# A change to a kernel

A Trainium2 kernel in Tile. Each change is traced through the code before it is run; then its result is given, and at the end why.

## The inputs

From the reference program:

~~~python
D_MODEL = 1024
BATCH = 1
SEQ = 1024
DEPTH = 1
ATTN_WIDTH = 512
N_HEADS = 8
HEAD_DIM = 64
N_KV_GROUPS = 2
HEADS_PER_GROUP = N_HEADS // N_KV_GROUPS
KV_WIDTH = N_KV_GROUPS * HEAD_DIM
CMP_LEN = 32
CMP_STRIDE = 16
CMP_HIDDEN = 256
SEL_BLOCK = 64
SEL_TOPN = 16
WINDOW = 512
Q_BLOCK = 64
N_BRANCH = 3
ROPE_THETA = 10000.0
SSM_WIDTH = D_MODEL - ATTN_WIDTH
SSM_GROUP = 16
SSM_GROUPS = SSM_WIDTH // SSM_GROUP
SSM_STATE = 64
SSM_CHUNK = 128
DT_MIN = 1e-3
DT_MAX = 1e-1
EPS = 1e-6
IN_WIDTH = ATTN_WIDTH + 6 * KV_WIDTH + ATTN_WIDTH + N_BRANCH * N_HEADS + 2 * SSM_WIDTH
kernel_name = "hymba_nsa_s5_hybrid"
~~~

The reference program's inputs, by name, type and shape:

~~~text
x: float32 [1, 1024, 1024]
c: float32 [1, 1024]
w_ada: float32 [1, 1024, 3072]
b_ada: float32 [1, 3072]
norm_g: float32 [1, 1024]
w_in: float32 [1, 1024, 2840]
q_norm_g: float32 [1, 64]
k_cmp_norm_g: float32 [1, 64]
k_slc_norm_g: float32 [1, 64]
k_win_norm_g: float32 [1, 64]
cmp_pos_k: float32 [1, 32, 64]
cmp_pos_v: float32 [1, 32, 64]
cmp_w1_k: float32 [1, 2048, 256]
cmp_w2_k: float32 [1, 256, 64]
cmp_w1_v: float32 [1, 2048, 256]
cmp_w2_v: float32 [1, 256, 64]
ssm_a_re: float32 [1, 32, 64]
ssm_a_im: float32 [1, 32, 64]
ssm_log_dt: float32 [1, 32]
ssm_b_re: float32 [1, 32, 64, 16]
ssm_b_im: float32 [1, 32, 64, 16]
ssm_c_re: float32 [1, 32, 16, 64]
ssm_c_im: float32 [1, 32, 16, 64]
ssm_d: float32 [1, 512]
glu_w: float32 [1, 512, 512]
glu_b: float32 [1, 512]
w_out: float32 [1, 1024, 1024]
~~~

## The kernel

This version passes the check below. Parts that the changes do not touch are left out, as marked.

~~~python
import math
from contextlib import ExitStack
import numpy as np
import concourse.bass as bass
import concourse.tile as tile
from concourse import mybir
from concourse._compat import with_exitstack
F32 = mybir.dt.float32
F32R = mybir.dt.float32r
BF = mybir.dt.bfloat16
F16 = mybir.dt.float16
I32 = mybir.dt.int32
AF = mybir.ActivationFunctionType
OP = mybir.AluOpType
AX = mybir.AxisListType
T = 1024
D = 1024
NT = 8
EPS = 1e-6
NEG = -1.0e30
P15 = 32768.0
N4, N2 = 15, 9
O_Q, O_KC, O_VC, O_KV, O_ZA, O_G, O_U, O_ZS = 0, 512, 640, 768, 1280, 1792, 1816, 2328
def f32(ap):
    return ap.bitcast(F32)
@with_exitstack
def hymba(ctx: ExitStack, tc: tile.TileContext, t, out, dbg=None):
# ... lines 28 to 30 left out
    const = ctx.enter_context(tc.tile_pool(name="const", bufs=1))
    work = ctx.enter_context(tc.tile_pool(name="work", bufs=2))
    ps = ctx.enter_context(tc.tile_pool(name="ps", bufs=2, space=bass.MemoryType.PSUM))
    dram = ctx.enter_context(tc.tile_pool(name="dram", bufs=1, space=bass.MemoryType.DRAM))
    pools = {}
    def open_pool(name, bufs, side):
        pools[name] = g = tc.tile_pool(name=name, bufs=bufs, side=side, reuse_waits="tile")
        return g.__enter__()
    def close_pool(name):
        pools.pop(name).__exit__(None, None, None)
    def w4(shape, dt, name):
        return work.tile(shape, dt, name=name, tag="w4", bufs=N4)
    def w2(shape, dt, name):
        return work.tile(shape, dt, name=name, tag="w2", bufs=N2)
    def ws(shape, dt, name, bufs=2):
        return work.tile(shape, dt, name=name, bufs=bufs)
    def pss(name):
        return ps.tile([128, 1024], F32, name=name, tag="S")
    def pmm(name):
        return ps.tile([128, 512], F32, name=name, tag="mm")
    def ppv(name):
        return ps.tile([128, 512], F32, name=name, tag="pv")
    def dma(o, i):
        sp.dma_start(o, i)
    def load(name, shape, src, dt=F32):
        x = const.tile(shape, dt, name=name)
        dma(x[:], src)
        return x
    def stt(o, a, s, b, o0, o1, **kw):
        dve.scalar_tensor_tensor(out=o, in0=a, scalar=s, in1=b, op0=o0, op1=o1, **kw)
    def tt(e, o, a, b, op):
        e.tensor_tensor(out=o, in0=a, in1=b, op=op)
    def ts(e, o, a, s1, s2, o0, o1=None):
        if o1 is None:
            e.tensor_scalar(o, a, s1, None, op0=o0)
        else:
            e.tensor_scalar(o, a, s1, s2, op0=o0, op1=o1)
    def rsqrt(y, v, n):
        r = ws([128, 16], F32, "rsq")[:, :n]
        ts(dve, y.bitcast(I32), v.bitcast(I32), -0.5, 1597463007.0, OP.mult, OP.add)
        for _ in range(3):
            stt(r, y, -0.5, y, OP.mult, OP.mult)
            tt(dve, r, r, v, OP.mult)
            stt(y, r, 1.5, y, OP.add, OP.mult)
    def halves(k):
        return slice(512 * k, 512 * k + 512)
    xr = t["x"].rearrange("(a p) d -> p a d", p=128)
    hp = open_pool("hp", 1, "left")
    xp = open_pool("xp", 1, "right")
    xt = [xp.tile([128, 4, 1024], F32, name=f"x{i}") for i in range(2)]
    cb = w4([128, 1024], F32, "cb")
    dma(cb[:], t["c"].partition_broadcast(128))
    for i in range(4):
        dma(xt[0][:, i, :], xr[:, i, :])
    ident = load("ident", [128, 128], t["ident"])
    bada = load("bada", [128, 24], t["b_ada"])
    ng = load("ng", [128, 8], t["norm_g"])
    winr = t["w_in"].rearrange("(k p) n -> p k n", p=128)
    def split_w(hi, lo, raw, low_on):
        act.copy(hi, raw)
        tt(low_on, lo, raw, f32(hi), OP.subtract)
    sc = w4([128, 1024], F32, "sc")
    act.activation(sc[:], cb[:], AF.Tanh, scale=0.5)
    stt(sc[:], sc[:], 1.0, cb[:], OP.add, OP.mult)
    macc = const.tile([128, 24], F32, name="macc")
    mod = const.tile([128, 24], F32, name="mod")
    scr = w4([128, 1024], F32, "scr")
    def mod_chunk(j):
        w = w4([128, 1024], F32, "wada")
        dma(w[:], t["w_adaT"][j * 128:(j + 1) * 128, :])
        stt(scr[:], w[:], 1.0, sc[:], OP.mult, OP.mult, accum_out=macc[:, j:j + 1])
    ss = const.tile([128, NT], F32, name="ss")
    rstd = const.tile([128, NT], F32, name="rstd")
    def x_norm(hf):
        for i in range(4 * hf, 4 * hf + 4):
            sq = w4([128, 1024], F32, "sq")
            act.activation(sq[:], xt[hf][:, i % 4, :], AF.Square, accum_out=ss[:, i:i + 1])
        v_ = ws([128, 16], F32, "vtmp")
        hs = slice(4 * hf, 4 * hf + 4)
        ts(dve, v_[:, :4], ss[:, hs], 1.0 / D, EPS, OP.mult, OP.add)
        rsqrt(rstd[:, hs], v_[:, :4], 4)
        for i in range(4 * hf, 4 * hf + 4):
            xi = xt[hf][:, i % 4, :]
            if i % 2:
                act.activation(xi, xi, AF.Copy, scale=rstd[:, i:i + 1])
            else:
                ts(dve, xi, xi, rstd[:, i:i + 1], None, OP.mult)
    hhi = [hp.tile([128, 4, 1024], F32R, name=f"hhi{i}") for i in range(2)]
    hlo = [hp.tile([128, 4, 1024], F32R, name=f"hlo{i}") for i in range(2)]
    def H(k, lo=False):
        return (hlo if lo else hhi)[k // 4][:, k % 4, :]
    gs = const.tile([128, 8], F32, name="gs")
    sh = const.tile([128, 8], F32, name="sh")
    def mods(k):
        mod_chunk(8 + k)
        mod_chunk(k)
        stt(mod[:, k:k + 1], macc[:, 8 + k:9 + k], 0.5, bada[:, 8 + k:9 + k], OP.mult, OP.add)
        stt(gs[:, k:k + 1], mod[:, k:k + 1], 1.0, ng[:, k:k + 1], OP.add, OP.mult)
        stt(sh[:, k:k + 1], macc[:, k:k + 1], 0.5, bada[:, k:k + 1], OP.mult, OP.add)
    def h_chunk(k, half, low_on):
        p = pmm("ptr")
        for i in range(4):
            pe.transpose(p[:, i * 128:(i + 1) * 128], xt[half][:, i, k * 128:(k + 1) * 128], ident[:])
        hf = w2([128, 512], F32, "hf")
        act.activation(hf[:], p[:], AF.Identity, scale=gs[:, k:k + 1], bias=sh[:, k:k + 1])
        dve.tensor_copy(H(k)[:, halves(half)], hf[:])
        tt(low_on, H(k, True)[:, halves(half)], hf[:], f32(H(k)[:, halves(half)]), OP.subtract)
    class TProj:
        def __init__(s, off, tiles):
            s.off, s.tiles = off, tiles
            s.w = {}
        def weights(s, k):
            raw = w2([128, 512], F32, "wraw")
            w = w4([128, 2, 512], F32R, "wsp")
            dma(raw[:], winr[:, k, s.off:s.off + 512])
            split_w(w[:, 0, :], w[:, 1, :], raw[:], pool)
            s.w[k] = w
        def mms(s, k):
            if k == 0:
                s.p = [pss("ptp") for _ in range(2)]
            w = s.w.pop(k)
            for n, i in enumerate(s.tiles):
                p = s.p[n // 2][:, halves(n % 2)]
                tsl = slice(i * 128, (i + 1) * 128)
                pe.matmul(p, H(k)[:, tsl], w[:, 0, :], start=k == 0, stop=False)
                pe.matmul(p, H(k)[:, tsl], w[:, 1, :], start=False, stop=False)
                pe.matmul(p, H(k, True)[:, tsl], w[:, 0, :], start=False, stop=k == 7)
    cw = {}
    def c_weights(off):
        raw = w4([128, 8, 128], F32, "wr1")
        hi = w4([128, 8, 128], F32R, "wh1")
        lo = w4([128, 8, 128], F32R, "wl1")
        dma(raw[:], winr[:, :, off:off + 128])
        split_w(hi[:], lo[:], raw[:], dve)
        cw[off] = hi, lo
    def c_proj(off, evac):
        hi, lo = cw.pop(off)
        for half in range(2):
            p = pmm("pcp")
            for k in range(8):
                for w, l in ((hi, False), (lo, False), (hi, True)):
                    pe.matmul(p[:], w[:, k, :], H(k, l)[:, halves(half)], start=(k == 0 and w is hi and not l),
                              stop=(k == 7 and l))
            evac(p, half)
    def tables():
        global_ = {}
        cs = w4([128, 2, 512], F32, "cs")
        dma(cs[:, 0, :], t["cos"].rearrange("p a d -> p (a d)"))
        dma(cs[:, 1, :], t["sin"].rearrange("p a d -> p (a d)"))
        c3 = cs[:, 0, :].rearrange("p (a d) -> p a d", d=64)
        s3 = cs[:, 1, :].rearrange("p (a d) -> p a d", d=64)
        g = const.tile([128, 7, 64], F32, name="gains")
        dma(g[:].rearrange("p a d -> p (a d)"), t["gains"].partition_broadcast(128))
        gb = lambda k: g[:, k, None, :].to_broadcast([128, 8, 64])
        C = w4([128, 8, 2, 64], F32, "tabC")
        S = w4([128, 8, 2, 64], F32, "tabS")
        for b in range(2):
            tt(pool, C[:, :, b, :], c3, gb(2 + 2 * b), OP.mult)
            tt(pool, S[:, :, b, :], s3, gb(3 + 2 * b), OP.mult)
        Cq = const.tile([128, 8, 64], F32, name="Cq")
        Sq = const.tile([128, 8, 64], F32, name="Sq")
        tt(pool, Cq[:], c3, gb(0), OP.mult)
        tt(pool, Sq[:], s3, gb(1), OP.mult)
        return C, S, Cq, Sq, g
    def head_rstd(r1, p, n):
        sqh = w4([128, 16, 64], F32, "sqh")
        act.activation(sqh[:, :n, :], p, AF.Square)
        s1 = ws([128, 16], F32, "s1")
        dve.tensor_reduce(out=s1[:, :n], in_=sqh[:, :n, :], axis=AX.X, op=OP.add)
        ts(dve, s1[:, :n], s1[:, :n], 1.0 / 64, EPS, OP.mult, OP.add)
        rsqrt(r1, s1[:, :n], n)
    def rope(o, a, C, S, m, n):
        b = w2([128, m, n, 64], F32, "ropeb")
        c = w2([128, m, n, 64], F32, "ropec")
        bc = lambda x: x[:, :, None, :].to_broadcast([128, m, n, x.shape[-1]])
        tt(dve, b[:, :, :, 0:32], a[:, :, :, 32:64], bc(S[:, :, 0:32]), OP.mult)
        tt(dve, b[:, :, :, 32:64], a[:, :, :, 0:32], bc(S[:, :, 32:64]), OP.mult)
        tt(dve, c[:], a, bc(C), OP.mult)
        f = lambda x: x[:].rearrange("p m n d -> p (m n) d")
        for k in range(2):
            tt(pool, o[:, :, k, :], f(c), f(b), OP.add)
    V = const.tile([128, 8, 4, 192], BF, name="V")
    kTd = dram.tile([128, 4, 1024], F32, name="kTd")
    def split3(dst, src, tmp):
        act.copy(dst[:, :, 0:64], src)
        tt(dve, tmp, src, dst[:, :, 0:64], OP.subtract)
        act.copy(dst[:, :, 64:128], tmp)
        tt(pool, dst[:, :, 128:192], tmp, dst[:, :, 64:128], OP.subtract)
    def kv_post(p, i):
        pr = p[:].rearrange("p (t b s g d) -> p (t b) s g d", t=2, b=2, s=2, g=2)
        kk = w2([128, 4, 2, 64], F32, "kk")
        act.copy(kk[:], pr[:, :, 0])
        for j in range(2):
            vt = w2([128, 4, 64], F32, "vt")
            pj = p[:, halves(j)].rearrange("p (b s g d) -> p b s g d", b=2, s=2, g=2)
            for b in range(2):
                split3(V[:, i + j, 2 * b:2 * b + 2], pj[:, b, 1], vt[:, 2 * b:2 * b + 2])
        k8 = kk[:].rearrange("p m g d -> p (m g) d")
        r1 = ws([128, 16], F32, "r1")
        head_rstd(r1[:, :8], k8, 8)
        tt(dve, k8, k8, r1[:, :8, None].to_broadcast([128, 8, 64]), OP.mult)
        kr = w4([128, 8, 2, 64], F32, "kr")
        C, S = tabs[0], tabs[1]
        rope(kr[:], kk[:], C[:, i:i + 2].rearrange("p t b d -> p (t b) d"),
             S[:, i:i + 2].rearrange("p t b d -> p (t b) d"), 4, 2)
        def part2():
            kh = w4([128, 4, 256], F32R, "kh")
            for j in range(2):
                pt = ppv("pkt")
                for b in range(4):
                    pe.transpose(pt[:, b * 128:(b + 1) * 128], kr[:, 4 * j + b].rearrange("p a d -> p (a d)"), ident[:])
                pt4 = pt[:].rearrange("p (b t) -> p b t", b=4)
                ks = kh[:, :, 128 * j:128 * j + 128]
                act.copy(ks, pt4)
                tt(dve, ks[64:128], pt4[64:128], f32(ks[64:128]), OP.subtract)
            dma(kTd[:, :, i * 128:i * 128 + 256], f32(kh[:]))
        return part2
    qd = [dram.tile([128, 2, 512], F32, name=f"qd{i}") for i in range(4)]
    def q_post(p, i):
        r1 = ws([128, 16], F32, "r1")
        p3 = p[:].rearrange("p (h d) -> p h d", d=64)
        head_rstd(r1[:], p3, 16)
        qn = w4([128, 16, 64], F32, "qn")
        tt(dve, qn[:], p3, r1[:, :, None].to_broadcast([128, 16, 64]), OP.mult)
        dma(qd[i // 2][:].rearrange("p a d -> p (a d)"), qn[:].rearrange("p h d -> p (h d)"))
    gcol = const.tile([128, 8, 24], F32, name="gcol")
    def gates():
        raw = w4([128, 8, 24], F32, "graw")
        w = w4([128, 8, 48], F32R, "gw")
        dma(raw[:], winr[:, :, O_G:O_G + 24])
        split_w(w[:, :, 0:24], w[:, :, 24:48], raw[:], pool)
        gsb = w4([128, 1024], F32, "gsb")
        for half in range(2):
            p = pmm("pg")
            for k in range(8):
                for l in (False, True):
                    pe.matmul(p[:48, :], w[:, k, :], H(k, l)[:, halves(half)], start=(k == 0 and not l),
                              stop=(k == 7 and l))
            act.copy(gsb[:48, halves(half)], p[:48, :])
        def part2():
            pt = ppv("pgt")
            for i in range(NT):
                pe.transpose(pt[:, i * 48:(i + 1) * 48], gsb[:48, i * 128:(i + 1) * 128], ident[:48, :48])
            p3 = pt[:, :384].rearrange("p (a c) -> p a c", c=48)
            act.copy(gcol[:], p3[:, :, 0:24])
            tt(dve, gcol[:], p3[:, :, 24:48], gcol[:], OP.add)
            act.activation(gcol[:], gcol[:], AF.Tanh, scale=0.5)
            ts(dve, gcol[:], gcol[:], 0.5 * P15, 0.5 * P15, OP.mult, OP.add)
        return part2
    cnt = [0]
    def sm(n=16):
        cnt[0] += 1
        return work.tile([128, 16], F32, name=f"sm{cnt[0]}", tag="sm", bufs=24)[:, :n]
    MAG = 12582912.0
# ... lines 285 to 303 left out
    def exp_full(o, x):
        n1, n2, q = exp_parts(x)
        stt(o, q, 1.0, n1, OP.add, OP.mult)
        tt(dve, o, o, n2, OP.mult)
        return n1, n2, q
    def reduce_2pi(o, x):
        k = sm()
        ts(dve, k, x, 0.15915494309189535, MAG, OP.mult, OP.add)
        ts(dve, k, k, MAG, None, OP.subtract)
        stt(o, k, -6.28125, x, OP.mult, OP.add)
        stt(o, k, -1.9350051879882812e-3, o, OP.mult, OP.add)
        stt(o, k, -3.0199159819567e-7, o, OP.mult, OP.add)
# ... lines 316 to 336 left out
    def cmul(ore, oim, ar, ai, br, bi, t1, t2, e=dve):
        tt(e, t1, ar, br, OP.mult)
        tt(e, t2, ai, bi, OP.mult)
        tt(e, ore, t1, t2, OP.subtract)
        tt(e, t1, ar, bi, OP.mult)
        tt(e, t2, ai, br, OP.mult)
        tt(e, oim, t1, t2, OP.add)
    v3 = lambda x, a, b: x[:, :a * b].rearrange("p (a b) -> p a b", b=b)
    par = {}
    def s5_params():
        sp_ = const.tile([128, 3, 16], F32, name="s5p")
        raw = w2([128, 512], F32, "s5b")
        bc = w4([128, 1024], F32, "s5c")
        dma(sp_[:], t["s5_a"])
        dma(raw[:], t["s5_bc"][:, 0:2, :].rearrange("p a n -> p (a n)"))
        dma(bc[:, 0:512], t["s5_bc"][:, 2:4, :].rearrange("p a n -> p (a n)"))
        ts(pool, bc[:, 256:512], bc[:, 256:512], -1.0, 0.0, OP.mult, OP.add)
        are, aim, ldt = sp_[:, 0, :], sp_[:, 1, :], sp_[:, 2, :]
        r3 = lambda x: x.rearrange("p (r c) -> p r c", c=16)
        bre, bim, cre, cim, bbr, bbi = (r3(x) for x in (raw[:, 0:256], raw[:, 256:512], bc[:, 0:256], bc[:, 256:512],
                                                        bc[:, 512:768], bc[:, 768:1024]))
        P = ws([128, 2, 16, 9], F32, "s5P", 1)[:]
        x_ = ws([128, 12, 16], F32, "s5x", 1)
        dt, xre, th, thr, rho1, sn, cs_, shf, emx, r8, s8, c8 = (x_[:, k, :] for k in range(12))
        exp_full(dt, ldt)
        tt(dve, xre, are, dt, OP.mult)
        tt(dve, th, aim, dt, OP.mult)
        reduce_2pi(thr, th)
        n1, n2, q = exp_full(rho1, xre)
        tn = sm()
        tt(dve, tn, n1, n2, OP.mult)
        tt(dve, emx, q, tn, OP.mult)
        stt(emx, tn, -1.0, emx, OP.add, OP.add)
        sincos(sn, cs_, shf, thr)
        dve.memset(P[:, 0, :, 0:1], 1.0)
        dve.memset(P[:, 1, :, 0:1], 0.0)
        tt(dve, P[:, 0, :, 1], rho1, cs_, OP.mult)
        tt(dve, P[:, 1, :, 1], rho1, sn, OP.mult)
        w1, w2_, w3 = sm(), sm(), sm()
        tt(dve, w1, shf, shf, OP.mult)
        tt(dve, w1, w1, rho1, OP.mult)
        stt(w1, w1, -2.0, emx, OP.mult, OP.add)
        tt(dve, w2_, are, are, OP.mult)
        tt(dve, w3, aim, aim, OP.mult)
        tt(dve, w2_, w2_, w3, OP.add)
        d4, d5, d6, lre, lim, fre, fim = (sm() for _ in range(7))
        dve.reciprocal(d4, w2_)
        tt(dve, lre, are, d4, OP.mult)
        stt(lim, aim, -1.0, d4, OP.mult, OP.mult)
        cmul(fre, fim, w1, P[:, 1, :, 1], lre, lim, d5, d6)
        ta, tb = w2([128, 512], F32, "ta"), w2([128, 512], F32, "tb")
        cmul(bbr, bbi, fre[:, :, None].to_broadcast([128, 16, 16]), fim[:, :, None].to_broadcast([128, 16, 16]),
             bre, bim, v3(ta, 16, 16), v3(tb, 16, 16))
        for a, lo_, hi_ in ((1, 2, 3), (2, 3, 5), (4, 5, 9)):
            n = hi_ - lo_
            cmul(P[:, 0, :, lo_:hi_], P[:, 1, :, lo_:hi_],
                 P[:, 0, :, a:a + 1].to_broadcast([128, 16, n]), P[:, 1, :, a:a + 1].to_broadcast([128, 16, n]),
                 P[:, 0, :, 1:1 + n], P[:, 1, :, 1:1 + n], v3(ta, 16, n), v3(tb, 16, n))
        th8, th8r, x8 = sm(), sm(), sm()
        ts(dve, th8, thr, 8.0, None, OP.mult)
        reduce_2pi(th8r, th8)
        ts(dve, x8, xre, 8.0, None, OP.mult)
        exp_full(r8, x8)
        sincos(s8, c8, shf, th8r)
        par.update(P=P, bbr=bbr, bbi=bbi, cre=cre, cim=cim, r8=r8, s8=s8, c8=c8)
    ud = [dram.tile([128, 8, 128], F32, name=f"ud{s}") for s in range(4)]
    yd = [dram.tile([128, 8, 128], F32, name=f"yd{s}") for s in range(4)]
    def u_job(s):
        U = w4([128, 8, 128], F32, "U")
        def evac(p, half):
            act.copy(U[:, :, 64 * half:64 * half + 64].rearrange("p i j -> p j i"),
                     p[:].rearrange("p (j i) -> p j i", i=8))
        c_proj(O_U + 128 * s, evac)
        dma(ud[s][:], U[:])
    class S5:
        def __init__(o, s):
            o.s = s
        def prep(o):
            s, P = o.s, par["P"]
            pr = slice(4 * s, 4 * s + 4)
            W = s4([128, 2, 512], F32, "s5W")
            CA = s4([128, 2, 4, 8, 16], F32, "s5CA")
            o.W, o.CA = [W[:, 0, :], W[:, 1, :]], [CA[:, 0], CA[:, 1]]
            v4_ = lambda x: x.rearrange("p (r i c) -> p r i c", r=4, c=16)
            W4 = [v4_(w) for w in o.W]
            ta, tb, tc_, td = (w2([128, 512], F32, n) for n in ("ta", "tb", "tc_", "td"))
            a1, a2 = v4_(ta[:]), v4_(tb[:])
            pb = lambda k, i0: P[:, k, pr, i0:i0 + 8, None].to_broadcast([128, 4, 8, 16])
            xb = lambda a: par[a][:, pr, None, :].to_broadcast([128, 4, 8, 16])
            tt(pool, a1, pb(0, 1), xb("cre"), OP.mult)
            tt(pool, a2, pb(1, 1), xb("cim"), OP.mult)
            tt(pool, o.CA[0], a1, a2, OP.add)
            tt(pool, a1, pb(0, 1), xb("cim"), OP.mult)
            tt(pool, a2, pb(1, 1), xb("cre"), OP.mult)
            tt(pool, o.CA[1], a1, a2, OP.subtract)
            cmul(W4[0], W4[1], pb(0, 0), pb(1, 0), xb("bbr"), xb("bbi"), v4_(tc_[:]), v4_(td[:]), dve)
        def tables(o):
            pr = slice(4 * o.s, 4 * o.s + 4)
            tab = s4([128, 2, 4, 128], F32, "s5tab")
            o.tab = tabc, tabs_ = tab[:, 0], tab[:, 1]
            ta, tb = w2([128, 512], F32, "ta"), w2([128, 512], F32, "tb")
            dve.tensor_copy(tabc[:, :, 0], par["c8"][:, pr])
            dve.tensor_copy(tabs_[:, :, 0], par["s8"][:, pr])
            n = 1
            while n < 128:
                cb_, sb_ = (x[:, :, n - 1:n].to_broadcast([128, 4, n]) for x in (tabc, tabs_))
                cmul(tabc[:, :, n:2 * n], tabs_[:, :, n:2 * n], tabc[:, :, 0:n], tabs_[:, :, 0:n], cb_, sb_,
                     v3(ta, 4, n), v3(tb, 4, n))
                n *= 2
        def mats(o):
            o.Tm = s4([128, 8, 128], F32, "s5T")
            Bm = s4([128, 2, 4, 128], F32, "s5B")
            o.Bm = [Bm[:, 0], Bm[:, 1]]
            pool.memset(o.Tm[:], 0.0)
            Kt = w4([16, 8, 128], F32, "Kt")
            for h in range(2):
                pk = ppv("pk")
                q0 = 64 * h
                for r in range(4):
                    rr = 4 * o.s + r
                    for k, bb, cc in ((0, par["bbr"], par["cre"]), (1, par["bbi"], par["cim"])):
                        lb = bb[q0:q0 + 64, rr, :]
                        pe.matmul(pk[:16, r * 128:r * 128 + 16], lb, cc[q0:q0 + 64, rr, :], start=k == 0 and r == 0,
                                  stop=False, skip_group_check=True)
                        pe.matmul(pk[:16, r * 128 + 16:r * 128 + 128], lb, o.CA[k][q0:q0 + 64, r, 0:7, :], start=False,
                                  stop=k == 1 and r == 3, skip_group_check=True)
                act.copy(Kt[:, h:8:2, :], pk[:16, :].rearrange("p (g m) -> p g m", g=4))
            for k in range(8):
                dma(o.Tm[16 * (7 - k):16 * (8 - k), :, 16 * k:128], Kt[:, :, 0:128 - 16 * k])
            for k in range(2):
                pw = ppv("pw")
                for r in range(4):
                    pe.transpose(pw[:, r * 128:(r + 1) * 128], o.W[k][:, r * 128:(r + 1) * 128], ident[:])
                act.copy(o.Bm[k], pw[:].rearrange("p (r m) -> p r m", r=4))
        def xload(o):
            o.X = s4([128, 8, 128], F32, "s5X")
            udr = ud[o.s][:].rearrange("(g c) i j -> c i g j", c=16)
            for k in range(8):
                dma(o.X[16 * (7 - k):16 * (8 - k)], udr[:, k])
        def scan(o):
            vv = []
            rho = w2([128, 4, 128], F32, "rho")
            dve.tensor_copy(rho[:], par["r8"][:, 4 * o.s:4 * o.s + 4, None].to_broadcast([128, 4, 128]))
            dve.memset(rho[:, :, 0:1], 0.0)
            rho = rho[:].rearrange("p r j -> p (r j)")
            for k in range(2):
                pvv = ppv("pvv")
                for r in range(4):
                    for g2 in range(2):
                        pe.matmul(pvv[64 * g2:64 * g2 + 64, r * 128:(r + 1) * 128],
                                  o.Bm[k][:, r, 64 * g2:64 * g2 + 64], o.X[:, 2 * r + g2, :], start=True, stop=True)
                vv.append(pvv[:].rearrange("p (r j) -> p r j", r=4))
            c, s_ = o.tab
            z = o.W + [w2([128, 512], F32, "z")[:] for _ in range(3)]
            z3 = [x.rearrange("p (r j) -> p r j", r=4) for x in z]
            tt(dve, z3[0], vv[0], c, OP.mult)
            tt(dve, z3[1], vv[1], s_, OP.mult)
            tt(dve, z3[2], vv[1], c, OP.mult)
            tt(dve, z3[3], vv[0], s_, OP.mult)
            tt(dve, z[0], z[0], z[1], OP.add)
            tt(dve, z[2], z[2], z[3], OP.subtract)
            dve.tensor_tensor_scan(out=z[1], data0=rho, data1=z[0], initial=0.0, op0=OP.mult, op1=OP.add)
            dve.tensor_tensor_scan(out=z[3], data0=rho, data1=z[2], initial=0.0, op0=OP.mult, op1=OP.add)
            tt(dve, z3[0], z3[1], c, OP.mult)
            tt(dve, z3[2], z3[3], s_, OP.mult)
            tt(dve, z[0], z[0], z[2], OP.subtract)
            tt(dve, z3[2], z3[1], s_, OP.mult)
            tt(dve, z3[4], z3[3], c, OP.mult)
            tt(dve, z[2], z[2], z[4], OP.add)
            o.st = [z3[0], z3[2]]
        def out(o):
            for h in range(2):
                py = ppv("py")
                q0 = 64 * h
                for r in range(4):
                    g, c0 = 2 * r + h, r * 128
                    pe.matmul(py[:, c0:c0 + 128], o.Tm[:, g, :], o.X[:, g, :], start=True, stop=False)
                    for k in range(2):
                        pe.matmul(py[:, c0 + 1:c0 + 128], o.CA[k][q0:q0 + 64, r], o.st[k][q0:q0 + 64, r, 0:127],
                                  start=False, stop=k == 1)
                Y = w2([128, 4, 128], F32, "Y")
                act.copy(Y[:], py[:].rearrange("p (g j) -> p g j", g=4))
                ydr = yd[o.s][:].rearrange("(r h c) i j -> h c i r j", c=16, h=2)[h]
                for k in range(8):
                    dma(ydr[:, k], Y[16 * k:16 * k + 16])
    kcT = const.tile([128, 128], F32, name="kcT")
    Vc = const.tile([128, 192], BF, name="Vc")
    kvc = const.tile([128, 2, 64], F32, name="kvc")
    GG, W1, HID = {}, {}, {}
    def cmp_load(nm):
        w1r = t["w1_" + nm].rearrange("(k p) n -> p k n", p=128)
        W1[nm] = []
        for q4 in range(4):
            W1[nm].append(w4([128, 4, 256], F32, "w1s"))
            dma(W1[nm][q4][:], w1r[:, 4 * q4:4 * q4 + 4, :])
    def cmp_job(off, nm):
        G = [w4([128, 8, 2, 64], F32, "G") for _ in range(2)]
        pos = ws([128, 16], F32, "pos")
        dma(pos[:], t["pos_" + nm])
        for a in range(2):
            pool.memset(G[a][:, :, 1, 63], 0.0)
            pool.tensor_copy(G[a][:, :, 0, 63], pos[:, 8 * a:8 * a + 8])
        def evac(p, half):
            for g in range(2):
                for jj in range(2):
                    src = p[64 * g:64 * g + 64, :].rearrange("p (n i) -> p i n", i=16)[:, jj:16:2, :]
                    e = act.copy if (g + jj) % 2 else dve.tensor_copy
                    gsl = slice(64 * jj, 64 * jj + 64)
                    n0 = 32 * half
                    n1 = min(63, n0 + 32)
                    e(G[0][gsl, :, g, n0:n1], src[:, :, 0:n1 - n0])
                    m0 = max(0, n0 - 1)
                    e(G[1][gsl, :, g, m0:n0 + 31], src[:, :, 32 - (n0 + 31 - m0):32])
        c_proj(off, evac)
        GG[nm] = G
    def cmp_hidden(b, nm):
        G, w1s = GG.pop(nm), W1.pop(nm)
        w2s = ws([128, 2, 64], F32, "w2s")
        dma(w2s[:], t["w2_" + nm].rearrange("(k p) n -> p k n", p=128))
        ph = ppv("ph")
        for m in range(2):
            for k in range(16):
                pe.matmul(ph[:, m * 128:(m + 1) * 128], w1s[k // 4][:, k % 4, m * 128:(m + 1) * 128],
                          G[k // 8][:, k % 8].rearrange("p g n -> p (g n)"), start=k == 0, stop=k == 15)
        ph3 = ph[:, :256].rearrange("p (m n) -> p m n", m=2)
        pb_ = ws([128, 2], F32, "pb_")
        dve.tensor_copy(pb_[:], ph3[:, :, 63])
        hx = w2([128, 2, 128], F32, "hx")
        hy = w2([128, 2, 128], F32, "hy")
        tt(dve, hx[:], ph3, pb_[:, :, None].to_broadcast([128, 2, 128]), OP.add)
        tt(dve, hy[:], hx[:], hx[:], OP.mult)
        ts(dve, hy[:], hy[:], 0.044715, 1.0, OP.mult, OP.add)
        tt(dve, hy[:], hy[:], hx[:], OP.mult)
        act.activation(hy[:], hy[:], AF.Tanh, scale=math.sqrt(2.0 / math.pi))
        ts(dve, hx[:], hx[:], 0.5, None, OP.mult)
        f = lambda a: a[:].rearrange("p m n -> p (m n)")
        stt(f(hy), f(hy), 1.0, f(hx), OP.add, OP.mult)
        HID[nm] = hy, w2s
    def cmp_out(b, nm):
        hy, w2s = HID.pop(nm)
        pc = ppv("pc")
        for m in range(2):
            pe.matmul(pc[:, :64], hy[:, m, :], w2s[:, m, :], start=m == 0, stop=m == 1)
        act.copy(kvc[:, b, :], pc[:, :64])
        if b:
            vtc = w2([128, 1, 64], F32, "vtc")
            split3(Vc[:, None, :], kvc[:, 1:2, :], vtc[:])
    def cmp_k():
        pool.memset(kcT[:], 0.0)
        kcn = w2([128, 2, 64], F32, "kcn")
        r1 = ws([128, 16], F32, "r1")
        head_rstd(r1[:, :1], kvc[:, 0:1, :], 1)
        for a in range(2):
            stt(kcn[:, a, :], kvc[:, 0, :], r1[:, 0:1], gains[:, 6, :], OP.mult, OP.mult)
        pt = ppv("pkct")
        pe.transpose(pt[:, :128], kcn[:].rearrange("p a d -> p (a d)"), ident[:])
        for g in range(2):
            sl = slice(64 * g, 64 * g + 64)
            act.copy(kcT[sl, sl], pt[sl, sl])
    zad = [dram.tile([128, 1024], F32, name=f"zad{s}") for s in range(4)]
    zsd = [dram.tile([128, 8, 128], F32, name=f"zsd{s}") for s in range(4)]
    def z_job(s, ssm):
        z_ = w4([128, 1024], F32, "zz")
        def evac(p, half):
            th_ = w2([128, 512], F32, "zth")
            act.activation(th_[:], p[:], AF.Tanh, scale=0.5)
            if ssm:
                o = z_[:].rearrange("p (i j) -> p j i", i=8)[:, 64 * half:64 * half + 64, :]
                f = lambda x: x.rearrange("p (j i) -> p j i", i=8)
                stt(o, f(th_[:]), 1.0, f(p[:]), OP.add, OP.mult)
            else:
                stt(z_[:, halves(half)], th_[:], 1.0, p[:], OP.add, OP.mult)
        c_proj((O_ZS if ssm else O_ZA) + 128 * s, evac)
        dma((zsd[s][:].rearrange("p i j -> p (i j)") if ssm else zad[s][:]), z_[:])
    mods(0)
    x_norm(0)
    for i in range(4, NT):
        dma(xt[1][:, i % 4, :], xr[:, i, :])
    kva = TProj(O_KV, (0, 1, 2, 3))
    kva.weights(0)
    for k in range(8):
        h_chunk(k, 0, pool)
        if k < 7:
            mods(k + 1)
            kva.weights(k + 1)
        if k == 3:
            x_norm(1)
        if k >= 1:
            kva.mms(k - 1)
    kva.mms(7)
    tabs = tables()
    Cq, Sq, gains = tabs[2:]
    kvb = TProj(O_KV, (4, 5, 6, 7))
    kvb.weights(0)
    kpa = [kv_post(kva.p[n], 2 * n) for n in range(2)]
    for k in range(8):
        h_chunk(k, 1, pool if k % 2 else dve)
        if k < 7:
            kvb.weights(k + 1)
        if k >= 1:
            kvb.mms(k - 1)
    close_pool("xp")
    s5p = open_pool("s5p", 8, "right")
    def s4(shape, dt, name):
        return s5p.tile(shape, dt, name=name, tag="s4")
    c_weights(O_U)
    kvb.mms(7)
    for f in kpa:
        f()
    def tproj(off, tiles):
        j = TProj(off, tiles)
        for k in range(2):
            j.weights(k)
        for k in range(8):
            if k + 2 < 8:
                j.weights(k + 2)
            j.mms(k)
        return j
    c_weights(O_U + 128)
    u_job(0)
    s5_params()
    kpb = [kv_post(kvb.p[n], 4 + 2 * n) for n in range(2)]
    S = [S5(s) for s in range(4)]
    c_weights(O_KC)
    u_job(1)
    for f in kpb:
        f()
    S[0].prep()
    S[0].tables()
    S[0].xload()
    c_weights(O_U + 256)
    cmp_job(O_KC, "k")
    cmp_load("k")
    S[0].mats()
    c_weights(O_VC)
    u_job(2)
    S[0].scan()
    S[1].prep()
    cmp_hidden(0, "k")
    S[0].out()
    S[1].tables()
    c_weights(O_U + 384)
    cmp_job(O_VC, "v")
    cmp_load("v")
    S[1].mats()
    S[1].xload()
    c_weights(O_ZS)
    u_job(3)
    cmp_out(0, "k")
    S[1].scan()
    S[2].prep()
    c_weights(O_ZS + 128)
    z_job(0, True)
    cmp_hidden(1, "v")
    S[1].out()
    S[2].tables()
    S[2].xload()
    qa = tproj(O_Q, (0, 1, 2, 3))
    S[2].mats()
    for n in range(2):
        q_post(qa.p[n], 2 * n)
    c_weights(O_ZS + 256)
    z_job(1, True)
    S[2].scan()
    S[3].prep()
    cmp_out(1, "v")
    cmp_k()
    g2 = gates()
    S[2].out()
    S[3].tables()
    S[3].xload()
    qb = tproj(O_Q, (4, 5, 6, 7))
    S[3].mats()
    for n in range(2):
        q_post(qb.p[n], 4 + 2 * n)
    g2()
    c_weights(O_ZS + 384)
    z_job(2, True)
    S[3].scan()
    c_weights(O_ZA)
    z_job(3, True)
    for j in range(16, 24):
        mod_chunk(j)
    for n in range(8):
        stt(mod[:, 16 + n:17 + n], macc[:, 16 + n:17 + n], 0.5, bada[:, 16 + n:17 + n], OP.mult, OP.add)
    c_weights(O_ZA + 128)
    z_job(0, False)
    S[3].out()
    c_weights(O_ZA + 256)
    z_job(1, False)
    c_weights(O_ZA + 384)
    close_pool("s5p")
    pa = open_pool("pa", 2, "right")
    def pslot(shape, dt, name):
        return pa.tile(shape, dt, name=name, tag="b16")
    kT = pslot([128, 4, 1024], F32R, "kT")
    for b in range(4):
        pool.dma_start(kT[:, b, :], kTd[:, b, :])
    dsk = load("dsk", [128, 4], t["ssm_d"])
    glb = load("glb", [128, 4], t["glu_b"])
    glb2 = const.tile([128, 4], F32, name="glb2")
    ts(dve, glb2[:], glb[:], 0.5, None, OP.mult)
    YH = {0: pslot([128, 4, 2, 512], F32R, "yh")}
    G2 = {}
    def second_pool():
        close_pool("hp")
        pb = open_pool("pb", 4, "left")
        G2["slot"] = lambda shape, dt, name: pb.tile(shape, dt, name=name, tag="b16")
        slot = G2["slot"]
# ... lines 746 to 787 left out
    def gate_row():
        gate[0] = w4([128, 1024], F32, "gate")
        for h in range(2):
            p = pmm("pgate")
            for n in range(4):
                j = 16 + 4 * h + n
                pe.transpose(p[:, n * 128:(n + 1) * 128], mod[:, j:j + 1].to_broadcast([128, 128]), ident[:])
            act.copy(gate[0][:, halves(h)], p[:])
    WO = {}
    def wout(half, k):
        if k == 0:
            slot = G2["slot"]
            WO[half] = slot([128, 4, 1024], F32R, "woh"), (pslot if half else slot)([128, 4, 1024], F32R, "wol")
        hi, lo = WO[half]
        raw = w4([128, 1024], F32, "woraw")
        r0 = 512 * half + 128 * k
        dma(raw[:], t["w_out"][r0:r0 + 128, :])
        tt(dve, raw[:], raw[:], gate[0][:], OP.mult)
        split_w(hi[:, k, :], lo[:, k, :], raw[:], pool)
    def outproj(p, ah, al, w, n):
        hi, lo = w
        cs = halves(n)
        for k in range(4):
            pe.matmul(p, ah(k), hi[:, k, cs], start=k == 0, stop=False)
            pe.matmul(p, ah(k), lo[:, k, cs], start=False, stop=False)
            pe.matmul(p, al(k), hi[:, k, cs], start=False, stop=k == 3)
    part = [dram.tile([128, 1024], F32, name=f"part{i}") for i in range(NT)]
    XO = {}
# ... lines 816 to 827 left out
    cmask = const.tile([128, 8, 64], BF, name="cmask")
    dmask = const.tile([128, 2, 128], BF, name="dmask")
    identb = const.tile([128, 128], BF, name="identb")
# ... lines 831 to 836 left out
    Q = {}
    def q_prep(i):
        qn = w2([128, 8, 64], F32, "qnl")
        dma(qn[:].rearrange("p h d -> p (h d)"), qd[i // 2][:, i % 2, :])
        qw = w2([128, 4, 2, 64], F32, "qw")
        for g in range(2):
            tt(dve, qw[:, :, g, :], qn[:, 4 * g:4 * g + 4, :], gains[:, 0, None, :].to_broadcast([128, 4, 64]), OP.mult)
        qr = w4([128, 8, 2, 64], F32, "qr")
        rope(qr[:], qn[:, None], Cq[:, i:i + 1, :], Sq[:, i:i + 1, :], 1, 8)
        Q[i] = qw, qr
    def q_trans(i):
        qw, qr = Q[i]
        qc = w2([128, 4, 128], F32, "qc")
        pt = pmm("pqc")
        for j in range(4):
            pe.transpose(pt[:, j * 128:(j + 1) * 128], qw[:, j].rearrange("p g d -> p (g d)"), ident[:])
        act.activation(qc[:].rearrange("p a b -> p (a b)"), pt[:], AF.Copy, scale=0.125)
        qh = w4([128, 8, 128], F32R, "qh")
        ql = w4([128, 8, 128], F32R, "ql")
        for g in range(2):
            pt = pmm("pqr")
            for j in range(4):
                pe.transpose(pt[:, j * 128:(j + 1) * 128], qr[:, 4 * g + j].rearrange("p a d -> p (a d)"), ident[:])
            qhv = qh[:, 4 * g:4 * g + 4, :].rearrange("p a b -> p (a b)")
            qlv = ql[:, 4 * g:4 * g + 4, :].rearrange("p a b -> p (a b)")
            act.activation(qhv, pt[:], AF.Copy, scale=0.125)
            stt(qlv, pt[:], 0.125, f32(qhv), OP.mult, OP.subtract)
        Q[i] = qh, ql, qc
# ... lines 865 to 892 left out
    PTS, UA = {}, {}
    def head_a(i, h):
# ... lines 895 to 898 left out
        for br in range(2):
            k0 = 0 if br == 0 else max(0, i - 4)
            nk = i + 1 - k0
            W = nk * 128
            S_ = pss("S")
# ... lines 904 to 916 left out
    def head_b(i, h):
        st, us = UA[i, h]
        dve.reciprocal(st[:, 4:6], st[:, 2:4])
        tt(dve, st[:, 6:8], st[:, 4:6], gcol[:, i, 3 * h + 1:3 * h + 3], OP.mult)
        hls = []
        for br, (pp, nk, k0) in enumerate(us):
            W = nk * 128
            hl = w4([128, 2048], F16, "hl")
            ts(pool, hl[:, :W], pp[:, :W], st[:, 6 + br:7 + br], 0.0, OP.mult, OP.add)
            hls.append(hl)
        UA[i, h] = st, us, hls
    def head_c(i, h):
        st, us, hls = UA.pop((i, h))
        for br, (pp, nk, k0) in enumerate(us):
            W = nk * 128
            hl = hls[br]
            stt(hl[:, W:2 * W], pp[:, :W], st[:, 6 + br:7 + br], hl[:, :W], OP.mult, OP.subtract)
            PT = w4([128, 16, 128], F16, "PT")
            sp.dma_start_transpose(PT[:, :2 * nk, :], hl[:, :2 * W])
            PTS[i, h, br] = PT, nk, k0
    AO, PO = {}, {}
# ... lines 938 to 945 left out
        for kk in range(nk):
# ... lines 947 to 964 left out
    AT = {}
    def attn_trans(i):
        A = AO.pop(i)
# ... lines 968 to 980 left out
    def attn_out(i, n):
        ath, atl = AT[i]
        if n == 0:
            XO[i] = w4([128, 1024], F32, "xo")
            dma(XO[i][:], part[i][:])
        xo = XO[i]
        p = pmm("po")
        outproj(p[:], lambda k: ath[:, k, :], lambda k: atl[:, k, :], WO[0], n)
        tt(dve, xo[:, halves(n)], p[:], xo[:, halves(n)], OP.add)
        dma(out.rearrange("(a p) d -> p a d", p=128)[:, i, halves(n)], xo[:, halves(n)])
# ... lines 991 to 1017 left out
    LAG = 4
    for n in range(len(heads) + LAG):
# ... lines 1020 to 1045 left out
        if late and not fills and n % 2:
            attn_out(*late.pop(0))
    for v in late:
        attn_out(*v)
    close_pool("pb")
    close_pool("pa")
def arrange(inputs):
    g = lambda n: np.asarray(inputs[n])[0]
    a = {}
    a["x"] = g("x")
    a["c"] = g("c")
    a["w_adaT"] = g("w_ada").T
    a["b_ada"] = g("b_ada").reshape(24, 128).T
    a["norm_g"] = g("norm_g").reshape(8, 128).T
    a["w_in"] = g("w_in")
    rows = []
    for n in ("q_norm_g", "k_slc_norm_g", "k_win_norm_g"):
        v = g(n)
        rows += [v, np.concatenate([v[32:], v[:32]])]
    a["gains"] = np.concatenate(rows + [g("k_cmp_norm_g")])
    for k in "kv":
        a["pos_" + k] = g("cmp_pos_" + k).reshape(16, 128).T
        a["w1_" + k] = g("cmp_w1_" + k)
        a["w2_" + k] = g("cmp_w2_" + k)
    pairs = lambda v: np.moveaxis(v.reshape((16, 2, 64) + v.shape[2:]), 0, 2).reshape((128, 16) + v.shape[2:])
    a["s5_a"] = np.stack([pairs(g("ssm_a_re")), pairs(g("ssm_a_im")),
                          pairs(np.broadcast_to(g("ssm_log_dt")[:, None], (32, 64)))], 1)
    a["s5_bc"] = np.stack([pairs(v).reshape(128, 256) for v in (
        g("ssm_b_re"), g("ssm_b_im"), g("ssm_c_re").transpose(0, 2, 1), g("ssm_c_im").transpose(0, 2, 1))], 1)
    a["ssm_d"] = g("ssm_d").reshape(4, 128).T
# ... lines 1076 to 1080 left out
    cos, sin = np.cos(ang).astype(np.float32), np.sin(ang).astype(np.float32)
    tile_ = lambda v: np.ascontiguousarray(v.reshape(8, 128, 64).transpose(1, 0, 2))
    a["cos"] = tile_(np.concatenate([cos, cos], 1))
    a["sin"] = tile_(np.concatenate([-sin, sin], 1))
# ... lines 1085 to 1092 left out
def kernel(**inputs):
# ... lines 1094 to 1097 left out
    for name, a in arrange(inputs).items():
        arrays[f"in_{name}_dram"] = a
        args[name] = nc.dram_tensor(f"in_{name}_dram", a.shape, mybir.dt.from_np(a.dtype), kind="ExternalInput").ap()
    out = nc.dram_tensor("out_0_dram", (T, D), F32, kind="ExternalOutput").ap()
# ... lines 1102 to 1106 left out
~~~

## The check

Each version is built for the chip and then run in the instruction-level simulator with its race detector on. The run must end, and the outputs must be finite and agree with the reference within bounds. A version can fail by a data race, a semaphore race, a deadlock, NaN or inf, wrong values, a read of memory that it has not written, or a refusal by the build. The simulator fills memory that was never written with NaN and refuses most reads of bytes that still belong to an earlier tile. Tile gives a tile its slot at its first write; tiles of one tag take their slots in the order in which the code first writes them, while other ready work may be reordered; a deadlock over slots is found when the kernel is built.

## Change 1, to the kernel above

~~~diff
--- before.py
+++ after.py
@@ -80,8 +80,8 @@
     xt = [xp.tile([128, 4, 1024], F32, name=f"x{i}") for i in range(2)]
     cb = w4([128, 1024], F32, "cb")
     dma(cb[:], t["c"].partition_broadcast(128))
-    for i in range(4):
-        dma(xt[0][:, i, :], xr[:, i, :])
+    for i in range(NT):
+        dma(xt[i // 4][:, i % 4, :], xr[:, i, :])
     ident = load("ident", [128, 128], t["ident"])
     bada = load("bada", [128, 24], t["b_ada"])
     ng = load("ng", [128, 8], t["norm_g"])
@@ -136,9 +136,10 @@
         dve.tensor_copy(H(k)[:, halves(half)], hf[:])
         tt(low_on, H(k, True)[:, halves(half)], hf[:], f32(H(k)[:, halves(half)]), OP.subtract)
     class TProj:
-        def __init__(s, off, tiles):
+        def __init__(s, off, tiles, other=None):
             s.off, s.tiles = off, tiles
-            s.w = {}
+            s.w = other.w if other else {}
+            s.last = other is not None
         def weights(s, k):
             raw = w2([128, 512], F32, "wraw")
             w = w4([128, 2, 512], F32R, "wsp")
@@ -148,7 +149,7 @@
         def mms(s, k):
             if k == 0:
                 s.p = [pss("ptp") for _ in range(2)]
-            w = s.w.pop(k)
+            w = s.w.pop(k) if s.last else s.w[k]
             for n, i in enumerate(s.tiles):
                 p = s.p[n // 2][:, halves(n % 2)]
                 tsl = slice(i * 128, (i + 1) * 128)
@@ -163,14 +164,17 @@
         dma(raw[:], winr[:, :, off:off + 128])
         split_w(hi[:], lo[:], raw[:], dve)
         cw[off] = hi, lo
+    def c_mms(p, w, half, k):
+        hi, lo = w
+        for w, l in ((hi, False), (lo, False), (hi, True)):
+            pe.matmul(p[:], w[:, k, :], H(k, l)[:, halves(half)], start=(k == 0 and w is hi and not l),
+                      stop=(k == 7 and l))
     def c_proj(off, evac):
-        hi, lo = cw.pop(off)
+        w = cw.pop(off)
         for half in range(2):
             p = pmm("pcp")
             for k in range(8):
-                for w, l in ((hi, False), (lo, False), (hi, True)):
-                    pe.matmul(p[:], w[:, k, :], H(k, l)[:, halves(half)], start=(k == 0 and w is hi and not l),
-                              stop=(k == 7 and l))
+                c_mms(p, w, half, k)
             evac(p, half)
     def tables():
         global_ = {}
@@ -401,12 +405,16 @@
         par.update(P=P, bbr=bbr, bbi=bbi, cre=cre, cim=cim, r8=r8, s8=s8, c8=c8)
     ud = [dram.tile([128, 8, 128], F32, name=f"ud{s}") for s in range(4)]
     yd = [dram.tile([128, 8, 128], F32, name=f"yd{s}") for s in range(4)]
-    def u_job(s):
+    def u_job(s, ready=None):
         U = w4([128, 8, 128], F32, "U")
         def evac(p, half):
             act.copy(U[:, :, 64 * half:64 * half + 64].rearrange("p i j -> p j i"),
                      p[:].rearrange("p (j i) -> p j i", i=8))
-        c_proj(O_U + 128 * s, evac)
+        if ready:
+            for half in range(2):
+                evac(ready[half], half)
+        else:
+            c_proj(O_U + 128 * s, evac)
         dma(ud[s][:], U[:])
     class S5:
         def __init__(o, s):
@@ -608,113 +616,109 @@
                 stt(z_[:, halves(half)], th_[:], 1.0, p[:], OP.add, OP.mult)
         c_proj((O_ZS if ssm else O_ZA) + 128 * s, evac)
         dma((zsd[s][:].rearrange("p i j -> p (i j)") if ssm else zad[s][:]), z_[:])
+    kva = TProj(O_KV, (0, 1, 2, 3))
+    c_weights(O_U)
+    kva.weights(0)
     mods(0)
     x_norm(0)
-    for i in range(4, NT):
-        dma(xt[1][:, i % 4, :], xr[:, i, :])
-    kva = TProj(O_KV, (0, 1, 2, 3))
-    kva.weights(0)
+    x_norm(1)
+    s5_params()
+    pu = [ppv("pu0") for _ in range(2)]
     for k in range(8):
         h_chunk(k, 0, pool)
+        h_chunk(k, 1, pool if k % 2 else dve)
         if k < 7:
             mods(k + 1)
             kva.weights(k + 1)
-        if k == 3:
-            x_norm(1)
         if k >= 1:
             kva.mms(k - 1)
-    kva.mms(7)
+            for half in range(2):
+                c_mms(pu[half], cw[O_U], half, k - 1)
     tabs = tables()
     Cq, Sq, gains = tabs[2:]
-    kvb = TProj(O_KV, (4, 5, 6, 7))
-    kvb.weights(0)
-    kpa = [kv_post(kva.p[n], 2 * n) for n in range(2)]
-    for k in range(8):
-        h_chunk(k, 1, pool if k % 2 else dve)
-        if k < 7:
-            kvb.weights(k + 1)
-        if k >= 1:
-            kvb.mms(k - 1)
     close_pool("xp")
     s5p = open_pool("s5p", 8, "right")
     def s4(shape, dt, name):
         return s5p.tile(shape, dt, name=name, tag="s4")
-    c_weights(O_U)
-    kvb.mms(7)
+    c_weights(O_U + 128)
+    kva.mms(7)
+    for half in range(2):
+        c_mms(pu[half], cw[O_U], half, 7)
+    kpa = [kv_post(kva.p[n], 2 * n) for n in range(2)]
+    u_job(0, pu)
+    c_weights(O_U + 256)
+    S = [S5(s) for s in range(4)]
+    S[0].prep()
+    u_job(1)
+    kvb = TProj(O_KV, (4, 5, 6, 7), kva)
+    for k in range(8):
+        kvb.mms(k)
     for f in kpa:
         f()
-    def tproj(off, tiles):
-        j = TProj(off, tiles)
-        for k in range(2):
-            j.weights(k)
-        for k in range(8):
-            if k + 2 < 8:
-                j.weights(k + 2)
-            j.mms(k)
-        return j
-    c_weights(O_U + 128)
-    u_job(0)
-    s5_params()
+    S[0].tables()
+    S[0].xload()
+    S[0].mats()
+    c_weights(O_U + 384)
+    u_job(2)
     kpb = [kv_post(kvb.p[n], 4 + 2 * n) for n in range(2)]
-    S = [S5(s) for s in range(4)]
     c_weights(O_KC)
-    u_job(1)
+    u_job(3)
+    S[0].scan()
     for f in kpb:
         f()
-    S[0].prep()
-    S[0].tables()
-    S[0].xload()
-    c_weights(O_U + 256)
     cmp_job(O_KC, "k")
     cmp_load("k")
-    S[0].mats()
+    S[0].out()
+    S[1].prep()
+    S[1].tables()
+    S[1].xload()
+    qa = TProj(O_Q, (0, 1, 2, 3))
+    for k in range(3):
+        qa.weights(k)
+    S[1].mats()
+    cmp_hidden(0, "k")
+    for k in range(8):
+        if k < 5:
+            qa.weights(k + 3)
+        qa.mms(k)
     c_weights(O_VC)
-    u_job(2)
-    S[0].scan()
-    S[1].prep()
-    cmp_hidden(0, "k")
-    S[0].out()
-    S[1].tables()
-    c_weights(O_U + 384)
+    S[1].scan()
+    cmp_out(0, "k")
+    for n in range(2):
+        q_post(qa.p[n], 2 * n)
+    qb = TProj(O_Q, (4, 5, 6, 7), qa)
     cmp_job(O_VC, "v")
     cmp_load("v")
-    S[1].mats()
-    S[1].xload()
+    for k in range(8):
+        qb.mms(k)
     c_weights(O_ZS)
-    u_job(3)
-    cmp_out(0, "k")
-    S[1].scan()
+    S[1].out()
     S[2].prep()
-    c_weights(O_ZS + 128)
-    z_job(0, True)
-    cmp_hidden(1, "v")
-    S[1].out()
     S[2].tables()
     S[2].xload()
-    qa = tproj(O_Q, (0, 1, 2, 3))
+    g2 = gates()
     S[2].mats()
-    for n in range(2):
-        q_post(qa.p[n], 2 * n)
-    c_weights(O_ZS + 256)
-    z_job(1, True)
-    S[2].scan()
-    S[3].prep()
-    cmp_out(1, "v")
-    cmp_k()
-    g2 = gates()
-    S[2].out()
-    S[3].tables()
-    S[3].xload()
-    qb = tproj(O_Q, (4, 5, 6, 7))
-    S[3].mats()
+    c_weights(O_ZS + 128)
+    cmp_hidden(1, "v")
+    z_job(0, True)
     for n in range(2):
         q_post(qb.p[n], 4 + 2 * n)
     g2()
+    S[2].scan()
+    cmp_out(1, "v")
+    c_weights(O_ZS + 256)
+    z_job(1, True)
+    cmp_k()
+    S[2].out()
+    S[3].prep()
+    S[3].tables()
+    S[3].xload()
     c_weights(O_ZS + 384)
     z_job(2, True)
-    S[3].scan()
+    S[3].mats()
     c_weights(O_ZA)
     z_job(3, True)
+    S[3].scan()
     for j in range(16, 24):
         mod_chunk(j)
     for n in range(8):
~~~

### Trace

1. The diff, hunk by hunk.
 - The `xr` loads: all eight go out together into `xt[0]` and `xt[1]`.
 - `TProj`: a second projection may share the dict `s.w`. `mms` pops only when `s.last`, so `wsp` tiles (tag w4) live across two projections.
 - `c_proj` is divided into `c_mms` plus a loop; PSUM tag mm.
 - `u_job` gains `ready`, two PSUM tiles that are already accumulated.
 - The main sequence: `c_weights(O_U)` and `s5_params` move early, and `pu` takes two tiles of tag pv. kva and kvb share weights, as do qa and qb. Later jobs are reordered. Tags w4 (15 slots), w2 (9 slots), S, mm and pv (2 each) are touched.

2. The loads. `xt[i // 4][:, i % 4, :]` for i = 0, 3, 4, 7 gives (0,0), (0,3), (1,0), (1,3), each fed from `xr[:, i, :]`. `x_norm(1)` now precedes the k loop and reads tiles written by i = 4..7. All eight slices are written once, before the normalisation in place, and Tile orders the DMA before the reader. This closes.

3. `c_mms`. Does the name `w` break the test `w is hi`? `hi, lo = w` runs first, and then the loop rebinds `w`. At k=0 the first matmul is (hi, False), so start is true; (lo, False) and (hi, True) have start false. At k=7 stop falls on (hi, True). The flags match those of the replaced loop, and `w[:, k, :]` is a [128,128] slice. This closes.

4. PSUM in the first loop. `kva.p` takes both S slots at k=0, two banks each. `pu` takes both pv slots, one bank each. `h_chunk` cycles mm. That makes 4 + 2 + 2 = 8 banks. The Trainium skill says that `first_mm` clears the bank on the written quadrants; here each accumulation group has a bank of its own, so interleaving kva with pu clears nobody's bits. The pv tag is next wanted by `pkt` in part2, after `u_job(0, pu)` has evacuated both halves. This closes.

5. `s5_params` now runs before the loop. Its inputs are `t["s5_a"]` and `t["s5_bc"]`, both kernel inputs. It stores `cre`, `cim`, `bbr` and `bbi`, which are views of the w4 tile `s5c`. Those views are read in `S[3].prep()` and `S[3].mats()`, so `s5c` holds a w4 slot through this whole section. The values are correct; the slot count must carry it.

6. w4 at the end of the k loop. `sc` and `scr` are still used by `mod_chunk(16..23)`: 2. `s5c`: 1. `wh1` and `wl1` for O_U, used until `c_mms(..., 7)`: 2. `wsp` for k = 0..7, none popped by kva and all read again by `kvb.mms(k)`: 8. The total is 13, and two slots rotate for `wada`. The loop itself fits.

7. `tables()` writes `cs`, `tabC`, `tabS`. 13 + 3 = 16 against 15. Does this already lock? `tabS` needs one release. `kva.mms(7)` and the two `c_mms(..., 7)` need H(7), old weights and PSUM that is already held, and no new w4 tile. They can run ahead and free O_U's `wh1` and `wl1`. `cs` is freed after the table products. This place closes.

8. `c_weights(O_U + 128)` comes next. Held now: `sc`, `scr`, `s5c` (3), eight `wsp` (11), `tabC` and `tabS`, read by every `kv_post` including kpb (13). `wr1` is 14 and `wh1` is 15. `split_w` needs `raw`, `hi` and `lo` together: `act.copy(hi, raw)`, then `tt(low_on, lo, raw, f32(hi), OP.subtract)`. So `wr1` cannot leave before `wl1` is written, and `wl1` would be the sixteenth tile. `wh1` is awaited by `u_job(1)`, which also needs `wl1`.

9. Which holder can leave first? `tabC` and `tabS` need kpb, hence kvb. `sc` and `scr` need late `wada` tiles, which follow `wl1` in tag order. `s5c` needs S5 work that also comes later than `wl1`. Only a `wsp` remains, through `kvb.mms(0)`. May the PE take it early? Its stationary operands H and weights are ready, but its four row tiles fill both `ptp` tiles, so both S slots must come back from `kva.p[0]` and `kva.p[1]`.

10. Release of `kva.p[0]`: in `kv_post`, `act.copy(kk[:], pr[:, :, 0])` and the `split3` calls use w2 tiles `kk`, `vt`, `vt` and the constant `V`. None is w4, so p[0] can be read out. n = 0 and n = 1 of `kvb.mms(0)` can run.

11. Release of `kva.p[1]`: the second `kv_post` writes its own `kk` first. In w2 the code's order of first writes is `kk`, `vt`, `vt`, `ropeb`, `ropec` for the first call, then `kk` for the second. So the second `kk` must follow the first call's `ropeb` and `ropec`. Those come from `rope(kr[:], kk[:], ...)` on a `kk` scaled by `r1`, and `r1` comes from `head_rstd`, whose `sqh = w4(...)` is first written after `wl1` in w4 order.

12. The cycle is closed. `wl1` waits for `wsp` 0; `wsp` 0 waits for n = 2, 3 of `kvb.mms(0)`; these wait for the S slot of `kva.p[1]`; that waits for the second `kk`; it waits behind `ropeb` in w2; that waits for `sqh`; `sqh` waits behind `wl1`. Reordering other ready work breaks no link: each is a slot, a data edge or a first-write order.

13. The remaining places. Sharing qa with qb holds eight `wsp` again, with `cmp_job(O_VC)` and `cmp_load("v")` between them, which is another crowded stretch; it is reached only after the first. `u_job(0, pu)` reads finished sums. No operand becomes illegal for its engine: pool still reads only SBUF in the changed lines. `glu` and `head_a`, among the parts left out, lie after this section and decide nothing here.

14. Weighing. No ordering gap or wrong value was found. The excess in step 8, sixteen w4 tiles needed against fifteen slots with the only release behind it, is met on every schedule that keeps the first-write order. The forecast is a slot deadlock found at build; the remaining doubt is whether the second `kk` is truly held behind `ropeb`.

Verdict before the run: it deadlocks (chance of passing: 12 in 100).

### Result

The version deadlocked.

~~~text
DeadlockException: Deadlock detected!
Tile ptp_1033 (needed by I-1040, InstMatmult from kernel.py::156) is waiting for a slot of tag 'S' of pool 'ps' (bufs=2); all of that tag's slots are held by ptp_1032, ptp_510.
Tile wl1_836 (needed by I-839, InstTensorTensor from kernel.py::62) is waiting for a slot of tag 'w4' of pool 'work' (bufs=15); all of that tag's slots are held by s5c_202, sc_90, scr_95, tabC_820, tabS_821, wh1_835, wr1_834, wsp_137, wsp_473, wsp_505, wsp_557, wsp_607, wsp_657, wsp_707, wsp_757.
If the tiles on a line above must be live at the same time, raise bufs= for their tag or give some of them another tag.
  line 1106, in kernel: with tile.TileContext(nc) as tc:
~~~

## Trying a fix

Steps 8 to 12 found this: wl1_836 is the sixteenth w4 tile against bufs=15, and ptp_1033 lacks the S slot of ptp_510, `kva.p[1]`. The repair must run both `kv_post` calls and `kvb`, freeing eight wsp, before `c_weights(O_U + 128)`, unless `bufs=` is raised, some tiles get another tag, or the code is changed so that another w4 tile is released before then.

~~~diff
--- before.py
+++ after.py
@@ -641,17 +641,17 @@
     def s4(shape, dt, name):
         return s5p.tile(shape, dt, name=name, tag="s4")
-    c_weights(O_U + 128)
     kva.mms(7)
     for half in range(2):
         c_mms(pu[half], cw[O_U], half, 7)
     kpa = [kv_post(kva.p[n], 2 * n) for n in range(2)]
+    kvb = TProj(O_KV, (4, 5, 6, 7), kva)
+    for k in range(8):
+        kvb.mms(k)
     u_job(0, pu)
+    c_weights(O_U + 128)
     c_weights(O_U + 256)
     S = [S5(s) for s in range(4)]
     S[0].prep()
     u_job(1)
-    kvb = TProj(O_KV, (4, 5, 6, 7), kva)
-    for k in range(8):
-        kvb.mms(k)
     for f in kpa:
         f()
~~~

After `tables()` thirteen w4 slots are held; each `sqh` passes through and two `kr` make fifteen. `kvb` then needs no new w4 tile, both S slots return, and eight wsp leave, so seven remain before `U` and the weights. The crowded place left is `cmp_load("v")`: seventeen tiles against fifteen, but `qb.mms` needs no w4 tile and can release wsp. No space is added. A hidden value fault or an order of w2 tiles is the remaining risk. Chance of passing: 82 in 100.

The patched version passed the check.

The patch cures the fault: the build finds slots for all tiles, and the run passed in the simulator, not on a chip. "The repair must run both `kv_post` calls and `kvb`" is too strong as to `kvb`: `kvb.mms` takes no `w4` tile, so once both `kv_post` calls had given back the S slots it could run ahead from behind the weights and release `wsp` tiles. That order was not run. Given up is the code order that put `u_job(0, pu)`, `S[0].prep()` and `u_job(1)` before `kvb`. `cmp_load("v")` passed unmended.

## Why change 1 failed

Tiles of one tag are first written in code order, and a first write needs a free slot, so a tile's slot is safe to wait for only if its release does not depend on the waiting tile or on a later tile of the same tag. The stated check gives the rule and the deadlock message bears it out. Before the change the last read of each `wsp` of kva was in `kva.mms`, so those slots came back without `kv_post`. Then kvb loaded its own, and only its first `wsp` was written before the two `kv_post` calls; `c_weights(O_U)` came after both. The change kept the eight of kva in their slots and put the three tiles of `c_weights(O_U + 128)` before both calls, ahead of their `sqh` in `w4` order.

On a chip. The build stops while the instructions are being ordered, so no program exists and nothing reaches a chip.

The trace in hindsight. The forecast of the trace was right. Step 8 decided it, and its fifteen holders are exactly the printed ones. Step 10 is borne out by `ptp_1032` holding an S slot, which `kva.p[0]` must have given back, and step 12 by `ptp_510` still holding the other while `ptp_1033` waits. Step 9 calls H and the weights both stationary; in `pe.matmul(p, H(k)[:, tsl], w[:, 0, :], ...)` H is stationary and the weights are the moving operand. Nothing in the forecast rests on that.

The doubt of step 14 about the second `kk` is not settled by name, since no `w2` wait is printed, but the pass of the patched version fits steps 11 and 12: there both `kv_post` calls come before the next weights. The qa and qb stretch of step 13 was reached and passed, with its weights still shared.

To carry over. When weight tiles are kept for a second projection, count every live tile of their tag at each allocation made while they are held. Then follow whether the reader that would free one waits, through slots of any tag and first-write order, on that same allocation or a later one of the tag.
